# A change to a kernel

A Trainium2 kernel in raw Bass. Each change is traced through the code before it is run; then its result is given, and at the end why.

## The inputs

From the reference program:

~~~python
D_MODEL = 1024
BATCH = 1
SEQ = 256
DEPTH = 2
DEC_BATCH = 8
DEC_SEQ = 8
PAST_LEN = 2048
PAGE_SIZE = 128
BRANCH_WIDTH = D_MODEL // 2
N_BRANCH = 3
LRU_WIDTH = BRANCH_WIDTH
LRU_BLOCKS = 8
LRU_BLOCK = LRU_WIDTH // LRU_BLOCKS
CONV_WIDTH = 4
LRU_C = 8.0
MLA_HEADS = 8
QK_NOPE = 64
QK_ROPE = 32
QK_HEAD = QK_NOPE + QK_ROPE
V_HEAD = BRANCH_WIDTH // MLA_HEADS
Q_LORA = D_MODEL // 4
KV_LORA = D_MODEL // 4
ROPE_THETA = 10000.0
Q_BLOCK = 128
ATTN_SCALE = QK_HEAD ** -0.5
CHUNK = 128
SGU_WIDTH = BRANCH_WIDTH
SGU_GROUPS = 4
SGU_GROUP_DIM = SGU_WIDTH // SGU_GROUPS
D_FF = ((8 * D_MODEL + 3 * 256 - 1) // (3 * 256)) * 256
EPS = 1e-6
NEG_INF = -1e30
OFF_CQ = LRU_WIDTH
OFF_CKV = OFF_CQ + Q_LORA
OFF_KPE = OFF_CKV + KV_LORA
OFF_U = OFF_KPE + QK_ROPE
OFF_V = OFF_U + SGU_WIDTH
OFF_G = OFF_V + SGU_WIDTH
IN_WIDTH = OFF_G + N_BRANCH * D_MODEL
kernel_name = 'hybrid_rglru_mla_chunkmlp_decode_step'
~~~

The reference program's inputs, by name, type and shape:

~~~text
x_prompt: float32 [1, 256, 1024]
x_sample: float32 [8, 8, 1024]
cache_kv_latent: float32 [2, 160, 128, 256]
cache_k_rope: float32 [2, 160, 128, 32]
page_table: int32 [8, 16]
state_rglru_h: float32 [2, 8, 512]
state_rglru_conv: float32 [2, 8, 3, 512]
attn_norm: float32 [2, 1024]
w_in: float32 [2, 1024, 5152]
conv_w: float32 [2, 4, 512]
conv_b: float32 [2, 512]
lru_gate_a_w: float32 [2, 8, 64, 64]
lru_gate_a_b: float32 [2, 8, 64]
lru_gate_x_w: float32 [2, 8, 64, 64]
lru_gate_x_b: float32 [2, 8, 64]
lru_lambda: float32 [2, 512]
q_a_norm: float32 [2, 256]
w_uq: float32 [2, 256, 768]
kv_a_norm: float32 [2, 256]
w_ukv: float32 [2, 256, 1024]
q_nope_norm: float32 [2, 64]
q_rope_norm: float32 [2, 32]
k_nope_norm: float32 [2, 64]
k_rope_norm: float32 [2, 32]
sgu_ln_g: float32 [2, 512]
sgu_ln_b: float32 [2, 512]
sgu_w: float32 [2, 4, 128, 128]
sgu_b: float32 [2, 4, 128]
w_branch: float32 [2, 3, 512, 1024]
w_out: float32 [2, 1024, 1024]
ffn_norm: float32 [2, 1024]
w_gate: float32 [2, 1024, 2816]
w_up: float32 [2, 1024, 2816]
w_down: float32 [2, 2816, 1024]
~~~

## The kernel

This version passes the check below. Parts that the changes do not touch are left out, as marked.

~~~python
from contextlib import ExitStack
import numpy as np
import concourse.bass as bass
from concourse import mybir
DEPTH, D, SEQ, NB, NT = 2, 1024, 256, 8, 8
TS = NB * NT
T = SEQ + TS
KT = D // 128
H, DN, DR, DV = 8, 64, 32, 64
HT = H * NT
KVL = 256
PAGE, NPG, PAST, NPHYS = 128, 16, 2048, 160
NF = 2816 // 128
UNIT = 1024
SLOTS = 3
N_A, N_D, N_E, N_F, N_G = 19, 36, 8, 2 * NF, NF
UNITS = N_A + N_D + N_E + N_F + N_G
U_D, U_E, U_F, U_G = N_A, N_A + N_D, N_A + N_D + N_E, N_A + N_D + N_E + N_F
assert UNITS % SLOTS == 0
EPS = 1e-6
SCALE = float((DN + DR) ** -0.5)
GELU_C = float(np.sqrt(2.0 / np.pi))
PGW = DR + KVL + 2
MASKED = -1e30
TAIL_RS, TAIL_MAX, TAIL_SPREAD, TAIL_EXP, TAIL_VALUES, TAIL_TRANSPOSE = 0, 4, 6, 7, 9, 12
def _columns(parts):
    at, n = {}, 0
    for name, width in parts:
        at[name] = (n, n + width)
        n += width
    return at, n
VEC, NVEC = _columns((("attn_g", 8), ("ffn_g", 8), ("conv_w", 16), ("conv_b", 4), ("ba", 4), ("bx", 4),
                      ("lam", 4), ("qa_g", 2), ("kva_g", 2), ("qn_g", 1), ("kn_g", 1), ("qr_g", 1),
                      ("kr_g", 1), ("ln_g", 4), ("ln_b", 4), ("h0", 4 * NB), ("conv0", 4 * NB * 3)))
CONST, NCONST = _columns((("ident", 128), ("blk64", 128), ("blk32", 128), ("rot", 128), ("sel", 512),
                          ("cos", T), ("sin", T), ("mask", 384)))
BANK_USES = [36, 36, 36, 35, 14, 18, 15, 7]
def build_program(nc, ins, outs):
    f32, f32r, i32 = mybir.dt.float32, mybir.dt.float32r, mybir.dt.int32
    ALU, ACT, AX = mybir.AluOpType, mybir.ActivationFunctionType, mybir.AxisListType
    ctx = ExitStack()
    def sb(name, shape, dt=f32, on=None):
        return (on or ctx).enter_context(nc.sbuf_tensor(name, shape, dt))
# ... lines 44 to 51 left out
    small = sb("small", [128, 48])
# ... lines 53 to 116 left out
    sraw = sb("sraw", [128, 2, NPG, 128], on=st4)
    kss = sb("kss", [128, 2, NPG, H], on=st4)
# ... lines 119 to 125 left out
    mg_hi, mg_lo = sb("mg_hi", [128, KT, T], f32r, on=st5), sb("mg_lo", [128, KT, T], f32r, on=st5)
    st6 = ExitStack()
    th = sb("th", [128, 6, T], on=st6)
    acc = sb("acc", [128, 2, T], on=st6)
    st6.close()
    tmpf = sb("tmpf", [128, KT, T], on=st5)
    hid_hi, hid_lo = sb("hid_hi", [128, NF, T], f32r, on=st5), sb("hid_lo", [128, NF, T], f32r, on=st5)
    fth = sb("fth", [128, 2, T], on=st5)
    fhd = sb("fhd", [128, 2, T], on=st5)
    st5.close()
    PS = ctx.enter_context(nc.psum_tensor("PS", [128, 8, 512], f32))
    eps_t = small[:, 47:48]
    def cst(name):
        return const[:, CONST[name][0]:CONST[name][1]]
    def v(name, i=0, n=1):
        return vec[:, VEC[name][0] + i:VEC[name][0] + i + n]
    def f(t):
        return t.bitcast(f32)
    S_E, S_S, S_Q, S_P, S_SP4, S_NSP4, S_HBA, S_HBX, S_GQK, S_HLN = 0, 4, 8, 12, 16, 20, 24, 28, 32, 36
    def sm(c, i=0, n=1):
        return small[:, c + i:c + i + n]
    waits_passed = ctx.enter_context(nc.semaphore("waits_passed"))
    class Signal:
        def __init__(self, name, per_layer, credit=0):
            self.sem = ctx.enter_context(nc.semaphore(name))
            self.per_layer, self.credit = per_layer, credit
        def at(self, l, n):
            return l * self.per_layer + (n + self.credit)
    loaded = Signal("inputs_loaded", 0)
    consts_set = Signal("consts_set", 0)
# ... lines 156 to 249 left out
    r4 = Signal("page_rotary_split", 4 * NB)
    qc = Signal("queries_placed", NB)
    pt_mm = Signal("page_transposed", NPG * NB)
    pt_hi = Signal("page_hi", NPG * NB)
    pt_lo = Signal("page_lo", NPG * NB)
    pk_mm = Signal("page_keys", NPG * NB)
    pk_rot = Signal("page_rotary_scores", NPG * NB)
    pk_sq = Signal("page_squared", NPG * NB)
    pk_s = Signal("page_scores_copied", NPG * NB)
    pk_r = Signal("page_rotary_copied", NPG * NB)
    pk_ss = Signal("page_norms", NPG * NB)
    s_rs = Signal("seq_rs", NB)
    s_used = Signal("seq_scores_used", NB)
    s_m1 = Signal("seq_page_max", NB)
    s_m1T = Signal("seq_max_transposed", NB)
    s_diag = Signal("seq_max_diagonal", NB)
    s_mb = Signal("seq_max_spread", NB)
    s_sub = Signal("seq_shifted", NB)
    s_exp = Signal("seq_exp", NB)
    s_pv = Signal("seq_pv", NB)
    s_o = Signal("seq_normalised", NB)
    s_oT = Signal("seq_transposed", NB)
    s_done = Signal("seq_done", NB)
    yv_mm = Signal("sample_values", 4)
    yvh = Signal("y1_hi_sample", 4)
# ... lines 275 to 287 left out
    def unit_at(c, i=0, step=0):
        return i * step + c, c % SLOTS, i * (step // SLOTS) + c // SLOTS
    tmp8_flat = tmp8[:].rearrange("p k t -> p (k t)")
    def vt(c):
        return tmp8_flat[:, 512 * c:512 * c + 512]
    def pages_in(b, par):
        return (b - par) * (2 * 16) + 4 * 16
    def nope(par):
        return sraw[:, par, :, 0:HT]
    def first_pages(b, p):
        return isinstance(b, int) and b == 0 and p < 2
    class Banks:
        def __init__(self):
            self.base, self.inside, self.i, self.step = [0] * 8, [0] * 8, None, None
        def last(self, l, b):
            n = self.base[b] + self.inside[b]
            return bank_free[b].at(l, n if self.i is None else self.i * self.step[b] + n)
        def take(self, l, b):
            n = self.last(l, b)
            self.inside[b] += 1
            return n
        def enter(self, i, body):
            self.leave(0)
            self.i, self.step = i, [body.count(b) for b in range(8)]
        def leave(self, times):
            if self.i is None:
                self.base = [a + b for a, b in zip(self.base, self.inside)]
            else:
                assert self.inside == self.step
                self.base = [a + times * b for a, b in zip(self.base, self.step)]
            self.inside, self.i, self.step = [0] * 8, None, None
# ... lines 319 to 321 left out
    def _(sp):
        sp.dma_start(x[:], ins["xT"]).then_inc(loaded.sem, 16)
        sp.dma_start(const[:], ins["consts"]).then_inc(loaded.sem, 16)
        sp.dma_start(table[:], ins["page_table"]).then_inc(loaded.sem, 16)
        for s in range(SLOTS):
            sp.dma_start(raw[:, s, :], ins["stream"][s]).then_inc(raw_in[s].sem, 16)
        def stream(l, first, groups):
            with sp.Fori(0, groups) as g:
                for s in range(SLOTS):
                    sp.wait_ge(lo_done.sem, l * UNITS + (g * SLOTS + (first * SLOTS + s + 1)))
                    sp.dma_start(raw[:, s, :], ins["stream"][bass.ds(l * UNITS + (g * SLOTS + (first * SLOTS + s + SLOTS)), 1)].rearrange(
                        "o p n -> p (o n)")).then_inc(raw_in[s].sem, 16)
        def load_pages(l, b, par):
            for p in range(NPG):
                at = sp.value_load(table[0:1, bass.ds(b * NPG + p, 1)], min_val=0, max_val=NPHYS - 1)
                sp.dma_start(page[par][:, p, 0:DR + KVL],
                             ins["cache"][bass.ds(l * NPHYS + at, 1)].rearrange("o p n -> p (o n)")
                             ).then_inc(page_in[par][p // 4].sem, 16)
        def layer(l, groups):
            stream(l, 0, 1)
            sp.wait_ge(unit_done.sem, unit_done.at(l, 0))
            load_pages(l, 0, 0)
            stream(l, 1, 6)
            sp.wait_ge(p_free.sem, p_free.at(l, 1))
            load_pages(l, 1, 1)
            with sp.Fori(1, NB // 2) as i:
                for par in range(2):
                    sp.wait_ge(s_pv.sem, s_pv.at(l, i * 2 + (par - 1)))
                    load_pages(l, i * 2 + par, par)
            stream(l, 7, groups)
        sp.wait_ge(loaded.sem, 48)
        with sp.Fori(0, DEPTH - 1) as l:
            layer(l, UNITS // SLOTS - 7)
        layer(DEPTH - 1, UNITS // SLOTS - 8)
        sp.wait_ge(x_ready.sem, (DEPTH * 2 + 1) * KT)
        sp.dma_start(outs["yT"], x[:]).then_inc(y_sent.sem, 16)
        sp.wait_ge(y_sent.sem, 16)
        sp.wait_ge(out_sent.sem, DEPTH * out_sent.per_layer)
    @block.gpsimd
    def _(pool):
        nc.gpsimd.memset(ones[:], 1.0).then_inc(consts_set.sem, 1)
        pool.wait_ge(loaded.sem, 48)
        with pool.Fori(0, DEPTH) as l:
            pool.wait_ge(h_ready.sem, h_ready.at(l, 0))
            pool.sem_inc(waits_passed, 1)
            pool.dma_start(vec[:], ins["vecs"][bass.ds(l, 1)].rearrange("o p n -> p (o n)")).then_inc(vec_in.sem, 16)
            pool.wait_ge(unit_done.sem, unit_done.at(l, 0))
            pool.sem_inc(waits_passed, 1)
            for t_, n_ in ((wgate, "wgate"), (wsp, "wsp"), (wss, "wss"), (sbias, "sbias")):
                src = ins[n_][bass.ds(l, 1)]
# ... lines 372 to 374 left out
            pool.wait_ge(small_in.sem, small_in.at(l, 64))
            pool.sem_inc(waits_passed, 1)
            nc.gpsimd.affine_select(out=wsp[:], in_=wsp[:], compare_op=ALU.is_ge, fill=0.0, base=0,
                                    pattern=[[0, 4], [1, 128]], channel_multiplier=-1)
            nc.gpsimd.affine_select(out=wss[:], in_=wss[:], compare_op=ALU.is_ge, fill=0.0, base=0,
                                             pattern=[[0, 4], [1, TS]], channel_multiplier=-1).then_inc(sgu_w.sem, 1)
            pool.wait_ge(kpe_ready.sem, kpe_ready.at(l, 1))
            pool.sem_inc(waits_passed, 1)
            pool.wait_ge(cscaled.sem, cscaled.at(l, 2))
            pool.sem_inc(waits_passed, 1)
            pool.dma_start(outs["lat"][bass.ds(l, 1)].rearrange("o p k t -> p (o k) t"), lat[:]).then_inc(out_sent.sem, 16)
            pool.dma_start(outs["kpe"][bass.ds(l, 1)].rearrange("o p t -> p (o t)"), kpe[0:DR, :]).then_inc(out_sent.sem, 16)
            for n, src in ((0, va), (1, ua)):
                pool.wait_ge(gsq.sem, gsq.at(l, n + 1))
                pool.sem_inc(waits_passed, 1)
                nc.gpsimd.tensor_scalar(ge[:], ge[:], 0.044715, 1.0, ALU.mult, ALU.add)
                pool.drain()
                nc.gpsimd.tensor_tensor(ge[:], ge[:], src[:], ALU.mult).then_inc(garg.sem, 1)
                if n == 0:
                    pool.wait_ge(lru_h.sem, lru_h.at(l, 1))
                    pool.sem_inc(waits_passed, 1)
                    pool.dma_start(outs["hlast"][bass.ds(l, 1)].rearrange("o p k t -> p (o k) t"), hlast[:]).then_inc(out_sent.sem, 16)
                    pool.dma_start(outs["convn"][bass.ds(l, 1)].rearrange("o p k b t -> p (o k) b t"), convn[:]).then_inc(out_sent.sem, 16)
            pool.wait_ge(vln.sem, vln.at(l, 1))
            pool.sem_inc(waits_passed, 1)
            pool.dma_start(outs["vrows"][bass.ds(l, 1)].rearrange("o p k t -> p (o k) t"), va[:, :, SEQ:T]).then_inc(out_sent.sem, 16)
            pool.wait_ge(y2_ready.sem, y2_ready.at(l, 1))
            pool.sem_inc(waits_passed, 1)
            pool.wait_ge(y0_ready.sem, y0_ready.at(l, 1))
            pool.sem_inc(waits_passed, 1)
            pool.wait_ge(qpe_ready.sem, qpe_ready.at(l, 1))
            pool.sem_inc(waits_passed, 1)
            pool.wait_ge(out_sent.sem, out_sent.at(l, 80))
            pool.sem_inc(waits_passed, 1)
            for t_, n_ in ((wk_raw, "wk"), (wkT, "wkT"), (wv, "wv")):
                src = ins[n_][bass.ds(l, 1)]
                k = len(t_.shape) - 1
                src = src.rearrange("o p a b c -> p (o a) b c") if k == 3 else src.rearrange("o p a b -> p (o a) b")
                pool.dma_start(t_[:], src).then_inc(attw_in.sem, 16)
            nc.gpsimd.memset(qz[:], 0.0).then_inc(q_zeroed.sem, 1)
            nc.gpsimd.memset(qpz[:], 0.0).then_inc(q_zeroed.sem, 1)
            pool.drain()
            for r in range(4):
# ... lines 418 to 420 left out
            pool.wait_ge(sn_copied.sem, sn_copied.at(l, 1))
            pool.sem_inc(waits_passed, 1)
            pat = [[8, NB], [0, H], [1, NT]]
            nc.gpsimd.affine_select(out=snew[:], in_=snew[:], compare_op=ALU.is_ge, fill=MASKED, base=0,
                                    pattern=pat, channel_multiplier=-1)
            pool.drain()
            nc.gpsimd.affine_select(out=snew[:], in_=snew[:], compare_op=ALU.is_ge, fill=MASKED, base=0,
                                                pattern=[[-8, NB], [0, H], [0, NT]], channel_multiplier=1).then_inc(sn_ready.sem, 1)
            pool.wait_ge(abs_ready.sem, abs_ready.at(l, 1))
            pool.sem_inc(waits_passed, 1)
            pool.wait_ge(wk_ready.sem, wk_ready.at(l, 1))
            pool.sem_inc(waits_passed, 1)
            pool.wait_ge(y1p.sem, y1p.at(l, 4))
            pool.sem_inc(waits_passed, 1)
            for i in range(2):
                nc.gpsimd.memset(page[i][:, :, DR + KVL:PGW], 1.0)
            pool.drain().then_inc(p_free.sem, 1)
            def sequence(b, par, first_pair):
                if not first_pair:
                    pool.wait_ge(pk_mm.sem, pk_mm.at(l, (b - 1) * NPG))
                    pool.sem_inc(waits_passed, 1)
                q0 = 0 if par else 288
                for k in range(2):
                    src = qabs[:, k, bass.ds(b, 1), :].rearrange("p o (g c) -> p (o g) c", g=2)
                    nc.gpsimd.tensor_copy(comb_hi[:, k, :, q0:q0 + 32], src)
                pool.drain()
                for k in range(2):
                    src = qabs[:, k, bass.ds(b, 1), :].rearrange("p o (g c) -> p (o g) c", g=2)
                    last_ = nc.gpsimd.tensor_tensor(comb_lo[:, k, :, q0:q0 + 32], src,
                                                    f(comb_hi[:, k, :, q0:q0 + 32]), ALU.subtract)
                last_.then_inc(qc.sem, 1)
                for c in range(4):
                    pool.wait_ge(page_in[par][c].sem, page_in[par][c].at(l, pages_in(b, par)))
                    pool.sem_inc(waits_passed, 1)
                    if c >= 2 or not (isinstance(b, int) and b == 0):
                        pool.wait_ge(pt_mm.sem, pt_mm.at(l, b * NPG + (4 * c - 4)))
                        pool.sem_inc(waits_passed, 1)
                    s = c % 2
                    src = page[par][:, 4 * c:4 * c + 4, 0:DR].rearrange("p a (o c) -> p a o c", o=1).to_broadcast([128, 4, 2, DR])
                    dst = rope4[:, s].rearrange("p a (o c) -> p a o c", o=4)
                    nc.gpsimd.tensor_copy(dst[:, :, 0:2, :], src).then_inc(r4h.sem, 1)
                    pool.drain()
                    nc.gpsimd.tensor_tensor(dst[:, :, 2:4, :], src, f(dst[:, :, 0:2, :]), ALU.subtract).then_inc(r4.sem, 1)
            sequence(0, 0, True)
            sequence(1, 1, True)
            with pool.Fori(1, NB // 2) as i:
                sequence(2 * i, 0, False)
                sequence(2 * i + 1, 1, False)
    @block.tensor
    def _(pe):
        mm = nc.tensor.matmul
        pe.sem_inc(unit_done.sem, SLOTS)
        for b in range(8):
            pe.sem_inc(bank_free[b].sem, 1)
        pe.wait_ge(loaded.sem, 48)
        pe.wait_ge(consts_set.sem, 2)
        def tiles(out, slot, pairs, first=True, last=True):
            for n, (t, a_hi, a_lo) in enumerate(pairs):
                c = slice(128 * t, 128 * t + 128)
                for m, (w, a) in enumerate(((w_hi, a_hi), (w_hi, a_lo), (w_lo, a_hi))):
                    done = mm(out, w[:, slot, c], a, start=first and n == 0 and m == 0,
                              stop=last and n == len(pairs) - 1 and m == 2)
            return done
        def full_unit(l, u, slot, bank):
            pe.wait_ge(lo_done.sem, lo_done.at(l, u + 1))
            pe.wait_ge(bank_free[bank].sem, banks.take(l, bank))
            tiles(PS[:, bank, 0:T], slot, [(k, h_hi[:, k, :], h_lo[:, k, :]) for k in range(KT)]).then_inc(unit_done.sem, 1)
        def norm(l, n, tmp):
            pe.wait_ge(bank_free[4].sem, banks.take(l, 4))
            for m in range(KT):
                pe.wait_ge(sq_ready.sem, sq_ready.at(l, n * KT + m + 1))
                last = mm(PS[:, 4, 0:T], ones[:], tmp[:, m, :], start=m == 0, stop=m == KT - 1)
            last.then_inc(norm_sum.sem, 1)
        def grouped(out, lhsT, rhss):
            for n, r in enumerate(rhss):
                last = mm(out, lhsT, r, start=n == 0, stop=n == len(rhss) - 1)
            return last
        def project(l):
# ... lines 499 to 558 left out
            for c, b in ((0, 7), (1, 6), (2, 3)):
                n = 128 if c < 2 else TS
                pe.wait_ge(bank_free[b].sem, banks.take(l, b))
                pe.sem_inc(waits_passed, 1)
                for g in range(4):
                    last = nc.tensor.transpose(PS[0:n, b, 128 * g:128 * g + 128], va[:, g, 128 * c:128 * c + n], cst("ident"))
# ... lines 565 to 573 left out
        def prepare_attention(l):
# ... lines 575 to 603 left out
            pe.wait_ge(bank_free[3].sem, banks.take(l, 3))
            pe.sem_inc(waits_passed, 1)
            for k in range(2):
                last = nc.tensor.transpose(PS[0:TS, 3, 128 * k:128 * k + 128], lat[:, k, SEQ:T], cst("ident"))
# ... lines 608 to 621 left out
            def scores(h):
                b = h % 2
                pe.wait_ge(bank_free[b].sem, banks.take(l, b))
                for qt, c0, n in ((0, 0, 128), (1, 128, 256)):
                    t = slice(128 * qt, 128 * qt + 128)
                    mm(PS[:, b, c0:c0 + n], qz[:, h, t], kT[:, h // 2, 0:n], start=True, stop=False)
                    last = mm(PS[:, b, c0:c0 + n], qpz[:, h, t], kpe[:, 0:n], start=False, stop=True)
                last.then_inc(ps_mm.sem, 1)
# ... lines 630 to 647 left out
        def transposes(l, b, p, par):
            s = p % 2
            if not first_pages(b, p):
                pe.wait_ge(pt_lo.sem, pt_lo.at(l, b * NPG + (p - 1)))
                pe.wait_ge(pt_hi.sem, pt_hi.at(l, b * NPG + (p - 1)))
            if p % 4 == 0:
                pe.wait_ge(page_in[par][p // 4].sem, page_in[par][p // 4].at(l, pages_in(b, par)))
                pe.wait_ge(r4.sem, r4.at(l, b * 4 + (p // 4 + 1)))
            for k in range(2):
                nc.tensor.transpose(PS[:, 4 + s, 128 * k:128 * k + 128], page[par][:, p, DR + 128 * k:DR + 128 * k + 128], cst("ident"))
            nc.tensor.transpose(PS[:, 4 + s, 256:384], f(rope4[:, (p // 4) % 2, p % 4, :]), cst("ident")).then_inc(pt_mm.sem, 1)
        def keys(l, b, p, par, between):
# ... lines 660 to 666 left out
            if not first_pages(b, p):
                pe.wait_ge(pk_s.sem, pk_s.at(l, b * NPG + (p - 1)))
            mm(PS[:, 6 + par, 320:384], lt_hi[:, p % 4, 256:384], q128_of(b), start=True, stop=True).then_inc(pk_rot.sem, 1)
            c0 = 0 if par else 32
# ... lines 671 to 678 left out
        def q128_of(b):
            return q128[:, bass.ds(b, 1), :].rearrange("p o c -> p (o c)") if not isinstance(b, int) else q128[:, b, :]
        def seq_max(l, b, par):
            pe.wait_ge(s_m1.sem, s_m1.at(l, b + 1))
            pe.sem_inc(waits_passed, 1)
            nc.tensor.transpose(PS[0:HT, 6 + par, 260:388], m1[:], cst("ident")).then_inc(s_m1T.sem, 1)
        def seq_spread(l, b, par):
            pe.wait_ge(s_diag.sem, s_diag.at(l, b + 1))
            pe.sem_inc(waits_passed, 1)
            mm(PS[:, 6 + par, 388:388 + HT], ones[0:HT, :], mx[:, 1:1 + HT], start=True, stop=True).then_inc(s_mb.sem, 1)
        def seq_values(l, b, par):
            pe.wait_ge(s_exp.sem, s_exp.at(l, b + 1))
            pe.sem_inc(waits_passed, 1)
            o = PS[0:HT, 6 + par, 0:KVL + 2]
            for p in range(NPG):
                mm(o, sraw[:, par, p, 0:HT], page[par][:, p, DR:PGW], start=p == 0, stop=False)
            mm(o, snew_of(b), latnew[:], start=False, stop=True).then_inc(s_pv.sem, 1)
        def snew_of(b):
            return snp[:]
        def seq_transpose(l, b, par):
            pe.wait_ge(s_o.sem, s_o.at(l, b + 1))
            pe.sem_inc(waits_passed, 1)
            for k in range(2):
                last = nc.tensor.transpose(PS[:, 6 + par, 260 + 64 * k:324 + 64 * k], olat[:, 128 * k:128 * k + 128],
                                           cst("ident")[0:HT, 0:HT])
            last.then_inc(s_oT.sem, 1)
        def sequence(l, b, par, tail=True, last=False):
            for p in range(NPG):
                def two_pages_on():
                    if p + 2 < NPG:
                        transposes(l, b, p + 2, par)
                    elif not last:
                        transposes(l, b + 1, p + 2 - NPG, 1 - par)
                keys(l, b, p, par, two_pages_on)
                if tail and p == TAIL_MAX:
                    seq_max(l, b - 1, 1 - par)
                if tail and p == TAIL_SPREAD:
                    seq_spread(l, b - 1, 1 - par)
                if tail and p == TAIL_VALUES:
                    seq_values(l, b - 1, 1 - par)
                if tail and p == TAIL_TRANSPOSE:
                    seq_transpose(l, b - 1, 1 - par)
        def pages(l):
            for b in range(8):
                pe.wait_ge(bank_free[b].sem, banks.last(l, b))
            pe.wait_ge(sn_ready.sem, sn_ready.at(l, 1))
            pe.wait_ge(latnew_ready.sem, latnew_ready.at(l, 1))
            pe.wait_ge(q128_ready.sem, q128_ready.at(l, 1))
            transposes(l, 0, 0, 0)
            transposes(l, 0, 1, 0)
            sequence(l, 0, 0, tail=False)
            with pe.Fori(0, NB // 2 - 1) as i:
                sequence(l, 2 * i + 1, 1)
                sequence(l, 2 * i + 2, 0)
            sequence(l, NB - 1, 1, last=True)
            b = NB - 1
            seq_max(l, b, 1)
            seq_spread(l, b, 1)
            seq_values(l, b, 1)
            seq_transpose(l, b, 1)
            pe.wait_ge(s_done.sem, s_done.at(l, NB))
            pe.wait_ge(pk_s.sem, pk_s.at(l, NB * NPG))
            for j in range(4):
                for h in (2 * j, 2 * j + 1):
                    for k in range(2):
                        last = mm(PS[64 * (h % 2):64 * (h % 2) + 64, j, 0:TS], wv[:, k, 64 * h:64 * h + 64],
                                  olatT[:, k, h, :], start=k == 0, stop=k == 1)
                last.then_inc(yv_mm.sem, 1)
# ... lines 747 to 785 left out
            def down(u, k, slot, first=False, last=False):
                pe.wait_ge(lo_done.sem, lo_done.at(l, u + 1))
                pe.wait_ge(hid.sem, hid.at(l, k + 1))
                for m in range(KT):
                    if first:
                        pe.wait_ge(bank_free[m].sem, banks.take(l, m))
                    ins_ = tiles(PS[:, m, 0:T], slot, [(m, hid_of(hid_hi, k), hid_of(hid_lo, k))], first=first, last=last)
                    if m == KT - 1:
                        ins_.then_inc(unit_done.sem, 1)
                    elif last:
                        ins_.then_inc(down_mm.sem, 1)
            def hid_of(t, k):
                return t[:, k, :] if isinstance(k, int) else t[:, bass.ds(k, 1), :].rearrange("p o t -> p (o t)")
# ... lines 799 to 814 left out
    def _(act):
        def A(out, in_, func, **kw):
            return nc.scalar.activation(out, in_, func, **kw)
        def release(b):
            act.drain().then_inc(bank_free[b].sem, 1)
        def split(l, c, i=0, step=0):
            u, s, filled = unit_at(c, i, step)
            act.wait_ge(raw_in[s].sem, raw_in[s].at(l, filled * 16 + 16))
            act.wait_ge(unit_done.sem, unit_done.at(l, u - SLOTS + 1))
            A(w_hi[:, s, :], raw[:, s, :], ACT.Copy).then_inc(hi_done.sem, 1)
        def rs(out, sums, width, scale=1.0):
            A(out, sums, ACT.Ln, scale=scale / width, bias=eps_t[0:out.shape[0], 0:1])
            act.drain()
            return A(out, out, ACT.Exp, scale=-0.5)
        def norm(l, n, tmp):
# ... lines 830 to 838 left out
            act.wait_ge(norm_sum.sem, norm_sum.at(l, n + 1))
            rs(rb[:], PS[:, 4, 0:T], D).then_inc(rb_ready.sem, 1)
            release(4)
            for j in range(4):
                act.wait_ge(ht_ready.sem, ht_ready.at(l, 4 * n + j + 1))
                A(h_hi[:, 2 * j:2 * j + 2, :], tmp[:, 2 * j:2 * j + 2, :], ACT.Copy).then_inc(hh_ready.sem, 1)
        def evac(l, u, bank, dst, sq):
            act.wait_ge(unit_done.sem, unit_done.at(l, u + 1))
            A(dst, PS[:, bank, 0:T], ACT.Copy)
            if sq is not None:
                A(sq, PS[:, bank, 0:T], ACT.Square)
            act.drain().then_inc(a_copied.sem, 1)
            release(bank)
        def project(l):
# ... lines 853 to 861 left out
            act.wait_ge(cstat.sem, cstat.at(l, 1))
            rs(rt[:, 0, :], PS[:, 5, 0:T], 256).then_inc(crs.sem, 1)
            release(5)
            split(l, 6)
            evac(l, 4, 0, kpe[:], tmp8[:, 4, :])
            for u, bank in ((5, 1), (6, 2), (7, 3), (8, 0)):
# ... lines 868 to 874 left out
                if u == 5:
                    act.wait_ge(cstat.sem, cstat.at(l, 2))
                    rs(rt[:, 1, :], PS[:, 6, 0:T], 256).then_inc(crs.sem, 1)
                    release(6)
                    act.wait_ge(cscaled.sem, cscaled.at(l, 1))
                    A(cq_hi[:], cq[:], ACT.Copy).then_inc(chi.sem, 1)
                if u == 6:
                    act.wait_ge(cstat.sem, cstat.at(l, 3))
                    act.wait_ge(cscaled.sem, cscaled.at(l, 1))
                    rs(rt[:, 0, :], PS[:, 7, 0:T], DR).then_inc(crs.sem, 1)
                    release(7)
                    act.wait_ge(cscaled.sem, cscaled.at(l, 2))
# ... lines 887 to 927 left out
            act.wait_ge(qstat.sem, qstat.at(l, 1))
            rs(tmp8[:, 0:4, :], PS[:, 4:8, 0:T], DN).then_inc(qrs.sem, 1)
            for b in range(4, 8):
                release(b)
            split(l, 18)
            evac(l, 16, 0, ua[:, 1, :], None)
            act.wait_ge(qstat.sem, qstat.at(l, 2))
            rs(tmp8[:, 4:6, :], PS[:, 4:6, 0:T], DR).then_inc(qrs.sem, 1)
            release(4)
            release(5)
# ... lines 938 to 947 left out
            act.wait_ge(var_mm.sem, var_mm.at(l, 1))
            rs(rb[:], PS[:, 6, 0:T], 512, scale=0.25).then_inc(sgu_rs.sem, 1)
            release(6)
            A(ge[:], ua[:], ACT.Square).then_inc(gsq.sem, 1)
# ... lines 952 to 967 left out
        def prepare_attention(l):
# ... lines 969 to 995 left out
            act.wait_ge(kstat.sem, kstat.at(l, 1))
            rs(ksq[:], PS[:, 4:8, 0:T], DN).then_inc(krs.sem, 1)
            for b in range(4, 8):
                release(b)
        def prompt_attention(l):
            def exps(h):
                s, cols = h % 2, pst[:, h % 2, :]
                act.wait_ge(ps_max.sem, ps_max.at(l, h + 1))
                A(sp_[:, s, 0:128], sp_[:, s, 0:128], ACT.Exp, scale=SCALE, bias=cols[:, 2:3], accum_out=cols[:, 4:5])
                A(sp_[:, s, 128:384], sp_[:, s, 128:384], ACT.Exp, scale=SCALE, bias=cols[:, 3:4], accum_out=cols[:, 5:6])
                act.drain().then_inc(ps_exp.sem, 1)
# ... lines 1007 to 1009 left out
                    exps(h + 1)
                act.wait_ge(ps_tr.sem, ps_tr.at(l, h + 1))
                if h >= 2:
                    act.wait_ge(ps_pv.sem, ps_pv.at(l, h - 1))
                A(pT[:, h % 2, :], PS[:, 2 + h % 2, 0:384], ACT.Copy).then_inc(ps_pT.sem, 1)
                release(2 + h % 2)
                if h % 2:
                    act.wait_ge(ps_pv.sem, ps_pv.at(l, h + 1))
                    A(y1_hi[:, h // 2, 0:SEQ], PS[:, 4 + (h // 2) % 2, 0:SEQ], ACT.Copy).then_inc(y1h.sem, 1)
        def page_hi(l, b, p):
            act.wait_ge(pt_mm.sem, pt_mm.at(l, b * NPG + (p + 1)))
            A(lt_hi[:, p % 4, :], PS[:, 4 + p % 2, 0:384], ACT.Copy).then_inc(pt_hi.sem, 1)
        def seq_rs(l, b, par):
            act.wait_ge(pk_ss.sem, pk_ss.at(l, b * NPG + NPG))
            rs(kss[:, par], kss[:, par], DN).then_inc(s_rs.sem, 1)
        def seq_exp(l, b, par):
            act.wait_ge(s_sub.sem, s_sub.at(l, b + 1))
            A(nope(par), nope(par), ACT.Exp, scale=SCALE)
            A(snp[:], snp[:], ACT.Exp, scale=SCALE).then_inc(s_exp.sem, 1)
        def sequence(l, b, par, tail=True, last=False):
            q0 = 0 if par else 288
            if not (isinstance(b, int) and b < 2):
                act.wait_ge(s_pv.sem, s_pv.at(l, b - 1))
            for p in range(NPG):
                s = p % 2
                if p + 2 < NPG:
                    page_hi(l, b, p + 2)
                elif not last:
                    page_hi(l, b + 1, p + 2 - NPG)
                act.wait_ge(pk_mm.sem, pk_mm.at(l, b * NPG + (p + 1)))
                if not first_pages(b, p):
                    act.wait_ge(pk_ss.sem, pk_ss.at(l, b * NPG + (p - 1)))
                A(ksqp[:, s, :].rearrange("p (g c) -> p g c", g=2), PS[:, 2 * s:2 * s + 2, 32:288], ACT.Square).then_inc(pk_sq.sem, 1)
                A(sraw[:, par, p, 0:HT].rearrange("p (g c) -> p g c", g=2), PS[:, 2 * s:2 * s + 2, q0:q0 + 32], ACT.Copy).then_inc(pk_s.sem, 1)
                if tail and p == TAIL_RS:
                    seq_rs(l, b - 1, 1 - par)
                if tail and p == TAIL_EXP:
                    seq_exp(l, b - 1, 1 - par)
        def pages(l):
            act.wait_ge(y1p.sem, y1p.at(l, 4))
            page_hi(l, 0, 0)
            page_hi(l, 0, 1)
            sequence(l, 0, 0, tail=False)
            with act.Fori(0, NB // 2 - 1) as i:
                sequence(l, 2 * i + 1, 1)
                sequence(l, 2 * i + 2, 0)
            sequence(l, NB - 1, 1, last=True)
            seq_rs(l, NB - 1, 1)
            seq_exp(l, NB - 1, 1)
            for j in range(4):
                act.wait_ge(yv_mm.sem, yv_mm.at(l, j + 1))
                A(y1_hi[:, j, SEQ:T], PS[:, j, 0:TS], ACT.Copy).then_inc(yvh.sem, 1)
        def merge(l):
            with act.Fori(0, 4) as i:
                for j in range(9):
                    split(l, U_D + j + 2, i, 9)
                    if j < 6:
                        act.wait_ge(unit_done.sem, unit_done.at(l, i * 9 + (U_D + j + 1)))
                        b = (0, 1, 2, 3, 0, 1)[j]
                        if not j:
# ... lines 1070 to 1076 left out
        def ffn(l):
# ... lines 1078 to 1083 left out
            act.wait_ge(norm_sum.sem, norm_sum.at(l, 2))
            rs(rb[:], PS[:, 4, 0:T], D).then_inc(rb_ready.sem, 1)
            release(4)
            for j in range(4):
                act.wait_ge(ht_ready.sem, ht_ready.at(l, 4 + j + 1))
                A(h_hi[:, 2 * j:2 * j + 2, :], tmpf[:, 2 * j:2 * j + 2, :], ACT.Copy).then_inc(hh_ready.sem, 1)
            def hidden(fi, c, i, step, bank, s):
                u = i * step + c
                split(l, c + 2, i, step)
                act.wait_ge(unit_done.sem, unit_done.at(l, u + 1))
                A(fth[:, s, :], PS[:, bank, 0:T], ACT.Tanh, scale=0.5).then_inc(ff_t.sem, 1)
                split(l, c + 3, i, step)
                act.wait_ge(ff_p.sem, ff_p.at(l, fi + 1))
                dst = hid_hi[:, fi, :] if isinstance(fi, int) else hid_hi[:, bass.ds(fi, 1), :].rearrange("p o t -> p (o t)")
                A(dst, fhd[:, s, :], ACT.Copy).then_inc(ff_h.sem, 1)
# ... lines 1099 to 1106 left out
            split(l, U_G + 21)
        act.wait_ge(consts_set.sem, 2)
        act.wait_ge(loaded.sem, 48)
        with act.Fori(0, DEPTH) as l:
# ... lines 1111 to 1117 left out
    def _(dve):
        V = nc.vector
        def release(b):
            dve.drain().then_inc(bank_free[b].sem, 1)
        def split(l, c, i=0, step=0):
            u, s, _ = unit_at(c, i, step)
            dve.wait_ge(hi_done.sem, hi_done.at(l, u + 1))
            V.tensor_tensor(w_lo[:, s, :], raw[:, s, :], f(w_hi[:, s, :]), ALU.subtract).then_inc(lo_done.sem, 1)
        def lo(out, whole, hi_):
            return V.tensor_tensor(out, whole, f(hi_), ALU.subtract)
        def over(t, n, at=1):
            return t.rearrange("p (o t) -> p o t", o=1).to_broadcast([t.shape[0], n, t.shape[1]])
# ... lines 1130 to 1167 left out
            def pair_lo(j):
                dve.wait_ge(hh_ready.sem, hh_ready.at(l, 4 * n + j + 1))
                lo(h_lo[:, 2 * j:2 * j + 2, :], tmp[:, 2 * j:2 * j + 2, :], h_hi[:, 2 * j:2 * j + 2, :]).then_inc(h_ready.sem, 1)
# ... lines 1171 to 1177 left out
        def project(l):
# ... lines 1179 to 1207 left out
            dve.drain()
            V.tensor_tensor(kpe[:], kpe[:], rt[:, 1, :], ALU.add).then_inc(kpe_ready.sem, 1)
            def conv(j):
                dve.wait_ge(a_copied.sem, a_copied.at(l, 5 + j + 1))
                outs_ = (xc[:, j, 0:SEQ], xc[:, j, SEQ:T].rearrange("p (b t) -> p b t", b=NB))
                srcs = (lambda k: xpp[:, j, k:k + SEQ], lambda k: xps[:, j, :, k:k + NT])
                for o, src in zip(outs_, srcs):
                    V.tensor_scalar(o, src(0), v("conv_w", j), v("conv_b", j), ALU.mult, ALU.add)
                for k in (1, 2, 3):
                    dve.drain()
                    for o, src in zip(outs_, srcs):
                        last = V.scalar_tensor_tensor(o, src(k), v("conv_w", 4 * k + j), o, ALU.mult, ALU.add)
                last = dve.drain()
                last.then_inc(conv_done.sem, 1)
# ... lines 1222 to 1235 left out
            dve.wait_ge(gth.sem, gth.at(l, 1))
            V.scalar_tensor_tensor(va[:], ge[:], 1.0, va[:], ALU.add, ALU.mult).then_inc(gelu.sem, 1)
            dve.wait_ge(lra.sem, lra.at(l, 1))
            V.tensor_scalar_max(mu[:], mu[:], 1e-30)
# ... lines 1240 to 1246 left out
            dve.wait_ge(mean_mm.sem, mean_mm.at(l, 1))
            V.scalar_tensor_tensor(va[:], over(PS[:, 4, 0:T], 4), -1.0 / 512, va[:], ALU.mult, ALU.add).then_inc(centred.sem, 1)
            release(4)
            dve.wait_ge(qrs.sem, qrs.at(l, 1))
# ... lines 1251 to 1279 left out
            dve.drain()
            V.tensor_tensor(qpe[:], qpe[:], tmp8[:, 6:8, :], ALU.add).then_inc(qpe_ready.sem, 1)
            split(l, 20)
            dve.wait_ge(y0h.sem, y0h.at(l, 1))
# ... lines 1284 to 1286 left out
            dve.wait_ge(gth.sem, gth.at(l, 2))
            V.scalar_tensor_tensor(ua[:], ge[:], 1.0, ua[:], ALU.add, ALU.mult).then_inc(gelu.sem, 1)
            dve.wait_ge(sgu_mm.sem, sgu_mm.at(l, 4))
            dve.wait_ge(small_in.sem, small_in.at(l, 64))
# ... lines 1291 to 1323 left out
            def masked_max(h):
                s, cols = h % 2, pst[:, h % 2, :]
                dve.wait_ge(ps_mm.sem, ps_mm.at(l, h + 1))
                V.tensor_tensor(sp_[:, s, :], PS[:, h % 2, 0:384], cst("mask"), ALU.add)
                release(h % 2)
                V.tensor_reduce(cols[:, 0:1], sp_[:, s, 0:128], AX.X, ALU.max)
                V.tensor_reduce(cols[:, 1:2], sp_[:, s, 128:384], AX.X, ALU.max)
                dve.drain()
                V.tensor_scalar_mul(cols[:, 2:4], cols[:, 0:2], -SCALE).then_inc(ps_max.sem, 1)
# ... lines 1333 to 1342 left out
                if h % 2 and h > 1:
                    pair_lo(l, h // 2 - 1)
            pair_lo(l, 3)
        def pair_lo(l, j):
            dve.wait_ge(y1h.sem, y1h.at(l, j + 1))
            lo(y1_lo[:, j, 0:SEQ], PS[:, 4 + j % 2, 0:SEQ], y1_hi[:, j, 0:SEQ]).then_inc(y1p.sem, 1)
            release(4 + j % 2)
        def page_lo(l, b, p):
            dve.wait_ge(pt_hi.sem, pt_hi.at(l, b * NPG + (p + 1)))
            lo(lt_lo[:, p % 4, :], PS[:, 4 + p % 2, 0:256], lt_hi[:, p % 4, 0:256]).then_inc(pt_lo.sem, 1)
        def scaled_scores(l, b, par):
            dve.wait_ge(s_rs.sem, s_rs.at(l, b + 1))
            inv = kss[:, par].rearrange("p a (h o) -> p a h o", o=1).to_broadcast([128, NPG, H, NT])
            by_head = nope(par).rearrange("p a (h t) -> p a h t", h=H)
            V.tensor_tensor(by_head, by_head, inv, ALU.mult).then_inc(s_used.sem, 1)
        def add_rotary(l, b, par):
            dve.drain()
            V.tensor_tensor(nope(par), nope(par), sraw[:, par, :, HT:2 * HT], ALU.add)
        def of_seq(t, b):
            return t[:, b, :] if isinstance(b, int) else t[:, bass.ds(b, 1), :].rearrange("p o c -> p (o c)")
        def page_max(l, b, par):
            dve.drain()
            V.tensor_reduce(m1[:], nope(par).rearrange("p a c -> p c a"), AX.X, ALU.max)
            dve.drain()
            V.tensor_tensor(m1[0:TS, :], m1[0:TS, :], of_seq(snew, b), ALU.max).then_inc(s_m1.sem, 1)
        def row_max(l, b, par):
            dve.wait_ge(s_m1T.sem, s_m1T.at(l, b + 1))
            V.tensor_reduce(mx[:, 0:1], PS[0:HT, 6 + par, 260:388], AX.X, ALU.max)
            dve.drain()
            V.tensor_scalar_mul(mx[:, 1:1 + HT], cst("ident")[0:HT, 0:HT], mx[:, 0:1]).then_inc(s_diag.sem, 1)
        def shift(l, b, par):
            dve.wait_ge(s_mb.sem, s_mb.at(l, b + 1))
            mb = PS[:, 6 + par, 388:388 + HT]
            V.tensor_tensor(nope(par), nope(par), over(mb, NPG), ALU.subtract)
            V.tensor_tensor(snp[:], of_seq(snew, b), mb[0:TS], ALU.subtract).then_inc(s_sub.sem, 1)
        def normalise(l, b, par):
            dve.wait_ge(s_pv.sem, s_pv.at(l, b + 1))
            V.reciprocal(mx[:, 1 + HT:2 + HT], PS[0:HT, 6 + par, KVL:KVL + 1])
            dve.drain()
            V.tensor_scalar_mul(olat[:], PS[0:HT, 6 + par, 0:KVL], mx[:, 1 + HT:2 + HT]).then_inc(s_o.sem, 1)
        def keep(l, b, par):
            dve.wait_ge(s_oT.sem, s_oT.at(l, b + 1))
            for k in range(2):
                last = V.tensor_copy(olatT[:, k, :, bass.ds(b * NT, NT)],
                                     PS[:, 6 + par, 260 + 64 * k:324 + 64 * k].rearrange("p (h t) -> p h t", h=H))
            last.then_inc(s_done.sem, 1)
        TAIL = {TAIL_RS: scaled_scores, TAIL_RS + 1: add_rotary, TAIL_RS + 2: page_max, TAIL_MAX: row_max,
                TAIL_SPREAD: shift, TAIL_VALUES: normalise, TAIL_TRANSPOSE: keep}
        def sequence(l, b, par, tail=True, last=False):
            for p in range(NPG):
                s = p % 2
                dve.wait_ge(pk_rot.sem, pk_rot.at(l, b * NPG + (p + 1)))
                V.tensor_copy(sraw[:, par, p, HT:2 * HT], PS[:, 6 + par, 320:384]).then_inc(pk_r.sem, 1)
                if p + 2 < NPG:
                    page_lo(l, b, p + 2)
                elif not last:
                    page_lo(l, b + 1, p + 2 - NPG)
                dve.wait_ge(pk_sq.sem, pk_sq.at(l, b * NPG + (p + 1)))
                V.tensor_reduce(kss[:, par, p, :], ksqp[:, s, :].rearrange("p (h c) -> p h c", h=H), AX.X, ALU.add).then_inc(pk_ss.sem, 1)
                if tail and p - 1 in TAIL:
                    TAIL[p - 1](l, b - 1, 1 - par)
        def pages(l):
            page_lo(l, 0, 0)
            page_lo(l, 0, 1)
            sequence(l, 0, 0, tail=False)
            with dve.Fori(0, NB // 2 - 1) as i:
                sequence(l, 2 * i + 1, 1)
                sequence(l, 2 * i + 2, 0)
            sequence(l, NB - 1, 1, last=True)
            for step in TAIL.values():
                step(l, NB - 1, 1)
            for j in range(4):
                dve.wait_ge(yvh.sem, yvh.at(l, j + 1))
                lo(y1_lo[:, j, SEQ:T], PS[:, j, 0:TS], y1_hi[:, j, SEQ:T]).then_inc(y1_ready.sem, 1)
# ... lines 1417 to 1445 left out
        def ffn(l):
            for m in range(KT):
                split(l, U_E + m + 2)
                dve.wait_ge(unit_done.sem, unit_done.at(l, U_E + m + 1))
                V.scalar_tensor_tensor(x[:, m, :], PS[:, m % 4, 0:T], 0.5, x[:, m, :], ALU.mult, ALU.add).then_inc(x_ready.sem, 1)
                release(m % 4)
            norm(l, 1, tmpf, "ffn_g")
# ... lines 1453 to 1472 left out
            with dve.Fori(0, 6) as i:
                for j in range(3):
                    split(l, U_G + 2 + j, i, 3)
            split(l, U_G + 20)
            split(l, U_G + 21)
            for m in range(KT):
                if m < KT - 1:
                    dve.wait_ge(down_mm.sem, down_mm.at(l, m + 1))
                else:
                    dve.wait_ge(unit_done.sem, unit_done.at(l, UNITS))
                V.scalar_tensor_tensor(x[:, m, :], PS[:, m, 0:T], 0.5, x[:, m, :], ALU.mult, ALU.add).then_inc(x_ready.sem, 1)
                release(m)
        V.memset(small[:], EPS).then_inc(consts_set.sem, 1)
        dve.wait_ge(loaded.sem, 48)
        dve.wait_ge(consts_set.sem, 2)
        dve.sem_inc(x_ready.sem, KT)
        dve.sem_inc(h_ready.sem, 1)
        dve.sem_inc(mg_sum.sem, 1)
        with dve.Fori(0, DEPTH) as l:
            project(l)
            prepare_attention(l)
            prompt_attention(l)
            pages(l)
            merge(l)
            ffn(l)
    ctx.close()
def _tiles(w, kt, mt):
    return w.reshape(kt, 128, mt, 128).transpose(2, 1, 0, 3)
def _fm(a):
    return a.T.reshape(-1, 128, a.shape[0]).transpose(1, 0, 2)
def _layer_stream(p, l):
    w_in = p["w_in"][l]
    cols = [w_in[:, 512:768], w_in[:, 768:1024], np.tile(w_in[:, 1024:1056], (1, 4)), w_in[:, 0:512], w_in[:, 1568:2080]]
# ... lines 1506 to 1522 left out
def _vectors(p, l):
    def col(a, n):
        return a.reshape(n, 128).T
    parts = {"attn_g": col(p["attn_norm"][l], 8), "ffn_g": col(p["ffn_norm"][l], 8),
# ... lines 1527 to 1529 left out
             "qn_g": np.tile(p["q_nope_norm"][l], 2)[:, None], "kn_g": np.tile(p["k_nope_norm"][l], 2)[:, None],
             "qr_g": np.tile(p["q_rope_norm"][l], 4)[:, None], "kr_g": np.tile(p["k_rope_norm"][l], 4)[:, None],
# ... lines 1532 to 1535 left out
def _constants():
# ... lines 1537 to 1542 left out
    c["sel"] = np.concatenate([np.kron(np.eye(4)[:, hh:hh + 1], np.tile(np.eye(DR), (1, 4))) for hh in range(4)], 1)
    inv = (np.float32(10000.0) ** (-np.arange(half, dtype=np.float32) / np.float32(half))).astype(np.float32)
    pos = np.concatenate([np.arange(SEQ), np.tile(PAST + np.arange(NT), NB)]).astype(np.float32)
    ang = np.tile((pos[:, None] * inv[None, :]).astype(np.float32), (1, 8)).T.astype(np.float64)
# ... lines 1547 to 1550 left out
def _blocks(w):
    o = np.zeros((128, 4, 128), w.dtype)
    for n in range(8):
        r = 64 * (n % 2)
        o[r:r + 64, n // 2, r:r + 64] = w[n]
    return o
def _spatial_small(w):
    o = np.zeros((TS, 4, TS), w.dtype)
    for b in range(NB):
        r = slice(NT * b, NT * b + NT)
        o[r, :, r] = w[:, :NT, :NT].transpose(2, 0, 1)
    return o
def _layout(p):
    L = range(DEPTH)
# ... lines 1565 to 1582 left out
_OUTS = {"yT": (128, KT, T), "lat": (DEPTH, 128, 2, T), "kpe": (DEPTH, DR, T), "hlast": (DEPTH, 128, 4, 1 + NB),
         "convn": (DEPTH, 128, 4, 1 + NB, 3), "vrows": (DEPTH, 128, 4, TS)}
def kernel(**inputs):
# ... lines 1586 to 1590 left out
    ins = {k: nc.dram_tensor("in_" + k, list(a.shape), mybir.dt.from_np(a.dtype), kind="ExternalInput").ap() for k, a in arrays.items()}
    outs = {k: nc.dram_tensor("out_" + k, list(s), mybir.dt.float32, kind="ExternalOutput").ap() for k, s in _OUTS.items()}
# ... lines 1593 to 1595 left out
    def rows(a):
        a = np.moveaxis(a, -1, -3)
        return np.swapaxes(a, -1, -2).reshape(a.shape[:-2] + (-1,))
# ... lines 1599 to 1607 left out
~~~

## The check

Each version is built for the chip and then run in the instruction-level simulator with its race detector on. The run must end, and the outputs must be finite and agree with the reference within bounds. A version can fail by a data race, a semaphore race, a deadlock, NaN or inf, wrong values, a read of memory that it has not written, or a refusal by the build. The simulator fills memory that was never written with NaN and refuses most reads of bytes that still belong to an earlier tile. The race detector takes semaphore waits and drains, with what follows from them, as order. Queue order serves between TensorE's matmuls and transposes, except in the row-tile case below; on another engine it does not order a compute instruction's write after an earlier compute instruction's read, whatever the distance. It also counts as data races, when nothing orders them, two engines on one PSUM bank and 32-partition quadrant, reads included; two matmuls from different row tiles of one tiling mode into one bank and quadrant; and two Pool instructions in which different Q7 cores both read or both write the same 16 partitions, the cores being counted from each operand's start partition. A wait on an engine's compute instruction covers its earlier compute instructions. Most reads of SBUF or PSUM bytes last written under another tensor's name are refused, padding included.

## Change 1, to the kernel above

~~~diff
--- before.py
+++ after.py
@@ -22,7 +22,7 @@
 GELU_C = float(np.sqrt(2.0 / np.pi))
 PGW = DR + KVL + 2
 MASKED = -1e30
-TAIL_RS, TAIL_MAX, TAIL_SPREAD, TAIL_EXP, TAIL_VALUES, TAIL_TRANSPOSE = 0, 4, 6, 7, 9, 12
+TAIL_SCORES, TAIL_MAX, TAIL_SPREAD, TAIL_EXP, TAIL_VALUES, TAIL_TRANSPOSE = 0, 4, 6, 7, 9, 12
 def _columns(parts):
     at, n = {}, 0
     for name, width in parts:
@@ -135,6 +135,7 @@
     st5.close()
     PS = ctx.enter_context(nc.psum_tensor("PS", [128, 8, 512], f32))
     eps_t = small[:, 47:48]
+    minus_half = small[:, 46:47]
     def cst(name):
         return const[:, CONST[name][0]:CONST[name][1]]
     def v(name, i=0, n=1):
@@ -259,7 +260,6 @@
     pk_r = Signal("page_rotary_copied", NPG * NB)
     pk_ss = Signal("page_norms", NPG * NB)
     s_rs = Signal("seq_rs", NB)
-    s_used = Signal("seq_scores_used", NB)
     s_m1 = Signal("seq_page_max", NB)
     s_m1T = Signal("seq_max_transposed", NB)
     s_diag = Signal("seq_max_diagonal", NB)
@@ -435,6 +435,12 @@
             for i in range(2):
                 nc.gpsimd.memset(page[i][:, :, DR + KVL:PGW], 1.0)
             pool.drain().then_inc(p_free.sem, 1)
+            def seq_rs(b, par):
+                pool.wait_ge(pk_ss.sem, pk_ss.at(l, b * NPG + NPG))
+                pool.sem_inc(waits_passed, 1)
+                nc.gpsimd.tensor_scalar(kss[:, par], kss[:, par], 1.0 / DN, EPS, ALU.mult, ALU.add)
+                pool.drain()
+                nc.gpsimd.tensor_tensor(kss[:, par], kss[:, par], minus_half.to_broadcast([128, NPG * H]).rearrange("p (a h) -> p a h", h=H), ALU.pow).then_inc(s_rs.sem, 1)
             def sequence(b, par, first_pair):
                 if not first_pair:
                     pool.wait_ge(pk_mm.sem, pk_mm.at(l, (b - 1) * NPG))
@@ -450,6 +456,8 @@
                                                     f(comb_hi[:, k, :, q0:q0 + 32]), ALU.subtract)
                 last_.then_inc(qc.sem, 1)
                 for c in range(4):
+                    if c == 2 and not (isinstance(b, int) and b == 0):
+                        seq_rs(b - 1, 1 - par)
                     pool.wait_ge(page_in[par][c].sem, page_in[par][c].at(l, pages_in(b, par)))
                     pool.sem_inc(waits_passed, 1)
                     if c >= 2 or not (isinstance(b, int) and b == 0):
@@ -466,6 +474,7 @@
             with pool.Fori(1, NB // 2) as i:
                 sequence(2 * i, 0, False)
                 sequence(2 * i + 1, 1, False)
+            seq_rs(NB - 1, 1)
     @block.tensor
     def _(pe):
         mm = nc.tensor.matmul
@@ -1019,9 +1028,6 @@
         def page_hi(l, b, p):
             act.wait_ge(pt_mm.sem, pt_mm.at(l, b * NPG + (p + 1)))
             A(lt_hi[:, p % 4, :], PS[:, 4 + p % 2, 0:384], ACT.Copy).then_inc(pt_hi.sem, 1)
-        def seq_rs(l, b, par):
-            act.wait_ge(pk_ss.sem, pk_ss.at(l, b * NPG + NPG))
-            rs(kss[:, par], kss[:, par], DN).then_inc(s_rs.sem, 1)
         def seq_exp(l, b, par):
             act.wait_ge(s_sub.sem, s_sub.at(l, b + 1))
             A(nope(par), nope(par), ACT.Exp, scale=SCALE)
@@ -1041,8 +1047,6 @@
                     act.wait_ge(pk_ss.sem, pk_ss.at(l, b * NPG + (p - 1)))
                 A(ksqp[:, s, :].rearrange("p (g c) -> p g c", g=2), PS[:, 2 * s:2 * s + 2, 32:288], ACT.Square).then_inc(pk_sq.sem, 1)
                 A(sraw[:, par, p, 0:HT].rearrange("p (g c) -> p g c", g=2), PS[:, 2 * s:2 * s + 2, q0:q0 + 32], ACT.Copy).then_inc(pk_s.sem, 1)
-                if tail and p == TAIL_RS:
-                    seq_rs(l, b - 1, 1 - par)
                 if tail and p == TAIL_EXP:
                     seq_exp(l, b - 1, 1 - par)
         def pages(l):
@@ -1054,7 +1058,6 @@
                 sequence(l, 2 * i + 1, 1)
                 sequence(l, 2 * i + 2, 0)
             sequence(l, NB - 1, 1, last=True)
-            seq_rs(l, NB - 1, 1)
             seq_exp(l, NB - 1, 1)
             for j in range(4):
                 act.wait_ge(yv_mm.sem, yv_mm.at(l, j + 1))
@@ -1354,7 +1357,7 @@
             dve.wait_ge(s_rs.sem, s_rs.at(l, b + 1))
             inv = kss[:, par].rearrange("p a (h o) -> p a h o", o=1).to_broadcast([128, NPG, H, NT])
             by_head = nope(par).rearrange("p a (h t) -> p a h t", h=H)
-            V.tensor_tensor(by_head, by_head, inv, ALU.mult).then_inc(s_used.sem, 1)
+            V.tensor_tensor(by_head, by_head, inv, ALU.mult)
         def add_rotary(l, b, par):
             dve.drain()
             V.tensor_tensor(nope(par), nope(par), sraw[:, par, :, HT:2 * HT], ALU.add)
@@ -1386,7 +1389,7 @@
                 last = V.tensor_copy(olatT[:, k, :, bass.ds(b * NT, NT)],
                                      PS[:, 6 + par, 260 + 64 * k:324 + 64 * k].rearrange("p (h t) -> p h t", h=H))
             last.then_inc(s_done.sem, 1)
-        TAIL = {TAIL_RS: scaled_scores, TAIL_RS + 1: add_rotary, TAIL_RS + 2: page_max, TAIL_MAX: row_max,
+        TAIL = {TAIL_SCORES: scaled_scores, TAIL_SCORES + 1: add_rotary, TAIL_SCORES + 2: page_max, TAIL_MAX: row_max,
                 TAIL_SPREAD: shift, TAIL_VALUES: normalise, TAIL_TRANSPOSE: keep}
         def sequence(l, b, par, tail=True, last=False):
             for p in range(NPG):
@@ -1482,7 +1485,9 @@
                     dve.wait_ge(unit_done.sem, unit_done.at(l, UNITS))
                 V.scalar_tensor_tensor(x[:, m, :], PS[:, m, 0:T], 0.5, x[:, m, :], ALU.mult, ALU.add).then_inc(x_ready.sem, 1)
                 release(m)
-        V.memset(small[:], EPS).then_inc(consts_set.sem, 1)
+        V.memset(small[:, 0:46], 0.0)
+        V.memset(minus_half, -0.5)
+        V.memset(eps_t, EPS).then_inc(consts_set.sem, 1)
         dve.wait_ge(loaded.sem, 48)
         dve.wait_ge(consts_set.sem, 2)
         dve.sem_inc(x_ready.sem, KT)
~~~

### Trace

1. Hunks in order.
 - Constant `TAIL_RS` becomes `TAIL_SCORES`, value 0 still.
 - `minus_half = small[:, 46:47]`, a new name on SBUF tensor `small` ([128, 48] fp32).
 - Signal `s_used` is dropped.
 - Pool gets `seq_rs(b, par)`: wait on `pk_ss`, `tensor_scalar` on `kss[:, par]`, drain, `tensor_tensor` with `ALU.pow`, increment `s_rs`.
 - Pool `sequence` calls `seq_rs(b - 1, 1 - par)` before chunk c == 2, except for b = 0; a last call `seq_rs(NB - 1, 1)` follows the loop.
 - ScalarE loses `seq_rs` and its two calls.
 - VectorE `scaled_scores` no longer increments `s_used`; the TAIL key is renamed.
 - VectorE's set-up memset of `small` is split in three: columns 0:46 to 0.0, 46 to -0.5, 47 to EPS.

2. Names left over. `TAIL_RS` was used in the ScalarE `sequence` (removed) and in `TAIL` (renamed, three places). `s_used` was incremented only in `scaled_scores`, and no printed line waits on it. Left-out parts are `keys`, `merge` and others; whether one names `s_used` cannot be seen, and its purpose belongs to page scores. `seq_rs` on ScalarE had callers at p == TAIL_RS and in `pages`, both removed. No dangling name is printed.

3. Columns of `small`. The uses are `S_E`=0 up to `S_HLN`=36, whose `sm` widths of 4 reach column 39. Column 46 is outside those. Could a hidden line write column 46 or read 40:46 expecting EPS? Offsets end at 36 plus four; the old fill of EPS in columns 0..39 was a placeholder, since layer parameters are computed there. lru_parameters is left out, so its reads cannot be checked; a read of a column it had not written would have been a read of EPS, improbable.

4. Set-up order. Three VectorE memsets, increment only on the last. Waiters: `act.wait_ge(consts_set.sem, 2)`, PE and DVE likewise; by the check's rule a wait on an engine's compute instruction covers its earlier compute instructions, so columns 0:46 and 46 are covered. The count stays at 2: Pool's `ones` memset and the last VectorE memset. The three regions are disjoint, so they have no write hazard among them.

5. Does Pool itself know that `minus_half` was written? Pool never waits on `consts_set`; it waits on `loaded`, then `h_ready.at(l, 0)`. The first read is in `seq_rs(0, 0)` after `pool.wait_ge(pk_ss.sem, pk_ss.at(l, NPG))`. `pk_ss` is incremented by VectorE's `tensor_reduce`, issued after `dve.wait_ge(consts_set.sem, 2)` in VectorE's stream. A wait on that instruction covers VectorE's earlier ones, memset included. Ordered.

6. Operands of the pow. `kss[:, par]` is [128, 16, 8]; `minus_half.to_broadcast([128, 128])` then rearranged with h=8 gives [128, 16, 8]. A stride-0 dim of count 128 splits into steps 0 and 0; the kernel already does `to_broadcast` on a width-1 dim, though there rearrange comes first. Splitting a zero-step dim is a plain product of steps. Both inputs in SBUF, fp32, so Pool may reach them. Is `ALU.pow` legal in a Pool `tensor_tensor`? The Trainium skill does not say; VectorE's cost pages mention no pow either. Pool runs software kernels, and nothing printed forbids it. Residual risk only.

7. Value. ScalarE computed Exp(-0.5·Ln(kss/64 + EPS)), since `rs` scales by 1/width with bias `eps_t`. Pool computes (kss·(1/64) + EPS)^(-0.5). The same function; the base is at least EPS, so no NaN. `tensor_scalar` takes two immediates as in `ge`'s use `0.044715, 1.0, ALU.mult, ALU.add`. The drain stands between the write and the read; each core handles its own 16 partitions, and all operands start at partition 0.

8. Pool neighbours. Before `seq_rs` in chunk c == 2 stands the `tensor_tensor` writing `rope4[:, 1]`, on different bytes. In-place `kss` write after the `tensor_scalar`: the pow reads and writes the same elements after the drain. The next Pool instruction after `seq_rs` writes `rope4[:, 0]`, disjoint from `kss`. No Pool conflict.

9. Counting `s_rs`. Calls: b=1 gives seq_rs(0, 0) with par 1, so `1 - par`=0. Loop i=1..3: b=2 gives seq_rs(1, 1), b=3 gives seq_rs(2, 0), through b=7 giving seq_rs(6, 0); then seq_rs(7, 1). Eight increments = `Signal("seq_rs", NB)`. VectorE waits `s_rs.at(l, b + 1)`. Matches. `isinstance(b, int)` is false for loop expressions, so the call is made there; `b - 1` with `2 * i` is arithmetic on a bass expression as in `(b - 1) * NPG`.

10. Hazards on `kss[:, par]`. VectorE writes page p of `kss[:, par]` for sequence b; Pool reads after `pk_ss` = 16(b+1), the last of that sequence. VectorE's read `inv` waits on `s_rs`. Next VectorE write to the same half is in sequence b+2, after `scaled_scores(b)` on VectorE itself, run in sequence b+1 at p=1. Write after earlier read on the same engine: queue order is not counted. Formerly what ordered it? For b+2 page 0 the `tensor_reduce` comes after many VectorE steps, including `dve.drain()` in `add_rotary` at p=2 of b+1. The drain completes the read. Ordered. Pool's write before VectorE's rewrite: through the `s_rs` wait.

11. Pool against ScalarE. Does ScalarE still touch `kss`? No; it writes `ksqp`. Did ScalarE's other waits lean on the removed `pk_ss` wait at p=0? The A into `ksqp[:, s]` waits on `pk_ss.at(l, b*NPG + p - 1)` for reuse, i.e. page p-2's reduce done. Intact. ScalarE writes `sraw[:, par]` for sequence b after `s_pv.at(l, b - 1)`, meaning b-2's values have been read on PE, which follows `s_exp` and VectorE's shift. Intact.

12. Deadlock. Pool in sequence b at c=2 waits `pk_ss` = 16b, the end of sequence b-1 on VectorE. Does finishing b-1 need anything Pool has yet to do? Pages of b-1 need `r4` of b-1, done, and `qc` of b-1, done. VectorE at the last pages of b-1 runs `page_lo(l, b, 0)` and `(b, 1)`, which need transposes of b pages 0 and 1, needing `r4` ≥ 4b+1: chunk 0 of b, issued before c=2. In b-1, TAIL steps run for b-2, needing `s_rs` = b-1, given by seq_rs(b-2) in Pool sequence b-1 c=2, earlier. Good.

13. The reverse: does VectorE need `s_rs` before Pool can reach it? VectorE at b, p=1 runs `scaled_scores(b-1)` and waits `s_rs` = b. Pool reaches seq_rs at c=2 after chunk 1, whose wait is `page_in[par][1]` and, for c=1, `pt_mm.at(l, b*NPG + 0)`, i.e. all transposes of b-1. Those are ahead. For b=1 c=0: `pt_mm.at(l, 12)`, fine. VectorE stalls before p=2; PE is at page 3 or so, while c=2's page waits follow seq_rs. `pk_ss` 16b already stands, since VectorE passed b-1. SP page loads for b wait `s_pv` of b-2: `page_in[par][1]` needs `s_pv.at(l, b - 1)`, which b-1's tail at p=9 gives, ahead of b. No cycle. At the end, seq_rs(7, 1) waits `pk_ss` 128, then VectorE's final TAIL proceeds.

14. Across layers: the next layer's Pool instructions follow seq_rs(7); the stacks reuse bytes of `kss` (`on=st4`) for `hid_lo` and others. Later writers come after VectorE's `scaled_scores` waited on Pool's `s_rs`, then `s_sub`, `s_pv`, `s_done`; the bytes' new writers follow `y1_ready`. Pool's last `kss` access is covered by that chain.

15. Semaphore race: `s_rs` has one incrementer, Pool, in order; `waits_passed` increments follow each Pool wait in the layer loop as before. A `pk_ss` wait from Pool is new; VectorE alone increments it monotonically.

16. Weighing: the riskiest new access is Pool reading `minus_half` without a `consts_set` wait; `pool.wait_ge(pk_ss.sem, ...)` closes it. The pow's legality on Pool is the remaining doubt. Forecast: passes.

Verdict before the run: it passes the check (chance of passing: 77 in 100).

### Result

The version failed with a data race.

~~~text
RaceCondition: Single-core race (core 0)
READ(sraw) without proper synchronization with prior op WRITE(sraw) which is Activation instruction #565, but this READ is only synchronized with Activation instructions through #564.
Prior Instruction I-8355 : ACT Activation out=[dt.float32@sraw_set+3968:[[4096, 128], [1, 64]]] in=[dt.float32@PS_set+1024:[[4096, 128], [512, 2], [1, 32]], 0, 1, 0] func=ActivationFunctionType.Copy  update:S[page_scores_copied]++1
Current Instruction I-10034 : DVE TensorTensor wait:S[seq_rs]>=R[DVE_tmp_9083] out=[dt.float32@sraw_set+2048:[[4096, 128], [128, 16], [1, 64]]] in=[dt.float32@sraw_set+2048:[[4096, 128], [128, 16], [1, 64]], dt.float32@kss_set+128:[[256, 128], [1, 128], [0, 8]]] op=AluOpType.mult 
~~~

## Trying a fix

The message sets a VectorE multiply in `scaled_scores`, gated by `seq_rs`, against ScalarE's raw-score copy, #565. In `sraw`, 3968 = 2048 + 15·128: half 1, page 15. VectorE's last ScalarE wait, `pk_sq`, covers only the Square before that copy, #564. Inside the sequences the tail runs at p=1, after the next sequence's `pk_sq` wait, which covers the copy. After sequence 7, `for step in TAIL.values()` has no such wait. The old ScalarE `seq_rs` followed the copies, so `s_rs` ordered them too. The change moved the `s_rs` increment to Pool, which waits only for VectorE's `pk_ss`. The multiply must wait for all sixteen `pk_s` increments of its sequence. Placed in `scaled_scores`, where the bytes are read, the wait serves every caller; Pool has no use for the scores.

~~~diff
--- before.py
+++ after.py
@@ -1356,4 +1356,5 @@
         def scaled_scores(l, b, par):
             dve.wait_ge(s_rs.sem, s_rs.at(l, b + 1))
+            dve.wait_ge(pk_s.sem, pk_s.at(l, b * NPG + NPG))
             inv = kss[:, par].rearrange("p a (h o) -> p a h o", o=1).to_broadcast([128, NPG, H, NT])
             by_head = nope(par).rearrange("p a (h t) -> p a h t", h=H)
~~~

The wait counts the page-15 copy, and the later Exp on ScalarE inherits that order through `s_sub`. The count is 16(b+1), or 128 of `NPG * NB` at the end. ScalarE reaches it without needing this tail, so no cycle arises; `pk_s` has one incrementing engine, so later increments follow the counted ones. What remains is a use in unprinted lines of columns of `small` that no longer hold EPS, or values from Pool's pow. Both seem unlikely. Chance of passing: 88 in 100.

The patched version passed the check.

The run confirms that the wait on `pk_s` closes the race and that Pool's pow builds and gives values within the bounds; the patched version was not run on a chip. The patch cures the fault and keeps the whole change. It adds order only in the tail of sequence 7, since for earlier sequences the `pk_sq` wait already covers the copy. The same wait in Pool's `seq_rs` would serve too, since `s_rs` would then carry the order to VectorE.

## Why change 1 failed

The deciding rule is the check's: a wait on an engine's compute instruction covers its earlier compute instructions, and nothing issued after it. Before the change, ScalarE itself incremented `s_rs` after its copies, so one wait carried both the norms and the scores.

On a chip (not run) the hazard is real: the Trainium skill's architecture page says engines synchronize only through semaphores and calls unsynced access a real hazard. Stale or partial scores are possible, though Pool's latency would likely hide it.

The trace in hindsight. Step 11 left the gap, though what it states holds. It asked whether ScalarE still touches `kss` and whether ScalarE's own waits had leaned on the removed one, and closed with "Intact". It never asked what VectorE's `dve.wait_ge(s_rs.sem, ...)` had carried while ScalarE made the increment. `scaled_scores` reads and writes `nope(par)`, which is `sraw[:, par, :, 0:HT]`, so the question reached beyond `kss`.

Step 10 traced `kss` alone, and step 9 checked the count of `s_rs`, not its new owner's reach. Step 13 followed the last `seq_rs(7, 1)` for deadlock and not for order, though that tail is the one with no next sequence in front of it. Step 6's doubt about pow did not come true: the patched version passed with it. Step 16 ranked Pool's read of `minus_half` as the riskiest access and left `sraw` out.

To carry over. When an increment moves from one engine to another, list for each waiter the earlier instructions of the old engine that the wait covered, and check that the new engine's waits, or the waiter's own other waits, reach every one whose data the waiter touches.
